# Modulated transformer block with windowed attention, gated convolution and feed-forward

A Trainium2 kernel in Tile, and a series of changes to it. Each change is traced through the code, then its result is given.

The kernel runs one conditioned transformer block over 1152 tokens in three chunks of 384: modulation and value projection, windowed attention for eight heads, a gated mix with a convolution, two layer norms and a squared-ReLU feed-forward. Most fp32 matmul operands are split into a high part (a ScalarE copy into F32R) and a low part (a subtract), and most products are three matmuls accumulated in a PSUM bank. Most weights pass through `Ring` objects, which load raw blocks by DMA, split them into `whi` and `wlo` slots and hand them to TensorE in order. Smaller work is queued in `jobs`, `bg` and `later` and issued between matmuls. Tile derives the semaphores and the slot releases from the accesses, while `tc.manual_schedule()` keeps the engine streams in the order of the code.

## The inputs

The reference program's inputs, by name, type and shape:

~~~text
x_prompt: float32 [1, 128, 1024]
x_sample: float32 [1, 1024, 1024]
cache_k: float32 [1, 1, 8, 128, 64]
cache_v: float32 [1, 1, 8, 128, 64]
c: float32 [1, 1024]
c_ctx: float32 [1024]
w_mod: float32 [1, 1024, 6144]
b_mod: float32 [1, 6144]
w_in: float32 [1, 1024, 5120]
rpb: float32 [1, 8, 15, 31]
conv_w: float32 [1, 3, 512]
conv_b: float32 [1, 512]
w_attn_proj: float32 [1, 512, 1024]
w_conv_proj: float32 [1, 512, 1024]
w_o: float32 [1, 1024, 1024]
ln1_g: float32 [1, 1024]
ln1_b: float32 [1, 1024]
w1: float32 [1, 1024, 4096]
b1: float32 [1, 4096]
w2: float32 [1, 4096, 1024]
b2: float32 [1, 1024]
ln2_g: float32 [1, 1024]
ln2_b: float32 [1, 1024]
~~~

## The kernel

This version passes the check below. Parts that the changes do not touch are left out, as marked.

~~~python
from collections import deque
from contextlib import ExitStack
import numpy as np
import concourse.bacc as bacc
import concourse.bass as bass
import concourse.tile as tile
from concourse import mybir
from concourse.bass_utils import run_bass_kernel_spmd
F32 = mybir.dt.float32
F32R = mybir.dt.float32r
BF16 = mybir.dt.bfloat16
AF = mybir.ActivationFunctionType
ALU = mybir.AluOpType
P = 128
D = 1024
KB = D // P
NLAT = 1024
NCTX = 128
NTOK = NLAT + NCTX
CH = 384
NCH = NTOK // CH
H = 8
HD = 64
NF = 32
ROWS = 16
GW = 64
WR = 8
WC = 16
ALPHA = 2.0 ** 0.25
EPS = 1e-5
NEG = -1e30
SCALE = HD ** -0.5
WCOL = (0, 8, 24, 32)
MOFF = (16, 8, 8, 0)
CTYPE = (0, 1, 1, 2)
QPIECES = (((0, 0, 0, 6),), ((0, 6, 0, 2), (1, 0, 128, 4)), ((1, 4, 0, 4), (0, 0, 256, 0)))
def tail_len(c):
    return 5 if c == NCH - 1 else 2
# ... lines 39 to 54 left out
class Ring:
    def __init__(self, nc, pool, name, seq, raw_bufs, bufs):
        self.nc, self.pool, self.name, self.seq = nc, pool, name, seq
        self.raw_bufs, self.bufs = raw_bufs, bufs
        self.raw, self.parts = {}, {}
        self.nload = self.nhi = self.nlo = self.nuse = 0
        self.given = {}
        self.more = None
    def extend(self, pool):
        self.more = pool, self.nload, self.nhi
    def tile(self, dtype, tag, i, bufs, kind):
        name = f"{self.name}{kind}{i}"
        if self.more and (i - self.more[1 if kind == "r" else 2]) % (bufs + 1) == bufs:
            return self.more[0].tile([P, 1024], dtype, tag=tag, name=name, bufs=1)
        return self.pool.tile([P, 1024], dtype, tag=tag, name=name, bufs=bufs)
    def load_to(self, n):
        n = min(n, len(self.seq), self.nlo + self.raw_bufs + (1 if self.more else 0))
        while self.nload < n:
            ap, w = self.seq[self.nload]
            t = self.tile(F32, "wraw", self.nload, self.raw_bufs, "r")
            self.nc.sync.dma_start(t[:, :w], ap)
            self.raw[self.nload] = t
            self.nload += 1
    def split_hi(self):
# ... lines 79 to 85 left out
        else:
            hi = self.tile(F32R, "whi", i, self.bufs, "h")
            lo = self.tile(F32R, "wlo", i, self.bufs, "l")
        self.nc.scalar.copy(hi[:, :w], self.raw[i][:, :w])
        self.parts[i] = (hi, lo)
        self.nhi += 1
    def split_lo(self, engine=None):
        i = self.nlo
        if i >= len(self.seq):
            return
        if self.nhi == i:
            self.split_hi()
        w = self.seq[i][1]
        hi, lo = self.parts[i]
        engine = engine or self.nc.vector
        engine.tensor_tensor(out=lo[:, :w], in0=self.raw.pop(i)[:, :w], in1=hi.bitcast(F32)[:, :w], op=ALU.subtract)
        self.nlo += 1
    def split_to(self, n):
        while self.nlo < min(n, len(self.seq)):
            self.split_lo()
    def take(self, ahead=1):
        i = self.nuse
        self.nuse += 1
        self.split_to(i + 1)
        r = self.parts.pop(i)
        self.split_to(i + 1 + ahead)
        self.load_to(len(self.seq))
        return r
def build(nc, aps, outs):
    tc_ctx = tile.TileContext(nc)
    with tc_ctx as tc, ExitStack() as ctx, tc.manual_schedule():
        emit(nc, tc, ctx, aps, outs)
def emit(nc, tc, ctx, aps, outs):
    def pool_on(stack, name, side="left", space=None, bufs=1):
        kw = {"space": space} if space is not None else {"side": side, "reuse_waits": "tile"}
        return stack.enter_context(tc.tile_pool(name=name, bufs=bufs, **kw))
    mm = nc.tensor.matmul
# ... lines 123 to 126 left out
    def f32(t):
        return t.bitcast(F32)
# ... lines 129 to 131 left out
    def bank(i):
        nbank[0] += 1
        return psum.tile([P, 512], F32, tag=f"b{i}", name=f"ps{nbank[0]}")
# ... lines 135 to 153 left out
    for c in range(NCH):
# ... lines 155 to 159 left out
        seq += [(aps["w2"][f], 1024) for f in range(NF - nt, NF)]
    ring = Ring(nc, ringp, "w", seq, 2, 3)
    n_act = [0]
    def act_chunk():
        n_act[0] += 1
        hi = actp.tile([P, KB, CH], F32R, tag="ahi", name=f"ahi{n_act[0]}", bufs=NCH)
        lo = actp.tile([P, KB, CH], F32R, tag="alo", name=f"alo{n_act[0]}", bufs=NCH)
        return hi, lo
    def split(hi, lo, src, eng="act"):
        if eng == "act":
            nc.scalar.copy(hi, src)
        else:
            pl.tensor_scalar(out=hi, in0=src, scalar1=1.0, scalar2=None, op0=ALU.mult)
        vec.tensor_tensor(out=lo, in0=src, in1=f32(hi), op=ALU.subtract)
    ident = const.tile([P, P], F32, name="ident")
    ones = const.tile([P, 2], F32, name="ones")
    vec.memset(ones, 1.0)
    eps = const.tile([P, 1], F32, name="eps")
    vec.memset(eps, EPS)
    cs = const.tile([P, KB, 2], F32, name="cs")
    dma(cs, aps["cs"])
    sil = const.tile([P, KB, 2], F32, name="sil")
    sil4 = const.tile([P, KB, 4], F32R, name="sil4")
    bcol = const.tile([P, KB, 2, 2], F32, name="bcol")
    mcol = const.tile([P, KB, 2, 2], F32, name="mcol")
    sel = const.tile([4, 2], F32, name="sel")
    cwb = const.tile([P, 4, 4], F32, name="cwb")
    b1c = const.tile([P, NF], F32, name="b1c")
    m2col = const.tile([P, 2, 2, KB], F32, name="m2col")
    vd = dram.tile([NTOK, H * HD], F32, name="vd")
    modd = dram.tile([2, 4 * D], F32, name="modd")
    h = [act_chunk() for _ in range(NCH)]
    def slices(lo, hi):
        r = []
        t = lo
        while t < hi:
            c, o = divmod(t, CH)
            w = min(CH - o, hi - t)
            r.append((c, o, t - lo, w))
            t += w
        return r
    with ExitStack() as s0:
        p0 = pool_on(s0, "p0", side="right")
        act(sil, cs, AF.Sigmoid)
        vec.tensor_tensor(out=sil, in0=cs, in1=sil, op=ALU.mult)
        nc.scalar.copy(sil4[:, :, 0:2], sil)
        vec.tensor_tensor(out=sil4[:, :, 2:4], in0=sil, in1=f32(sil4)[:, :, 0:2], op=ALU.subtract)
        xts, rows = {}, {}
        ring.given[0] = (p0.tile([P, 1024], F32R, name="wv0h"), p0.tile([P, 1024], F32R, name="wv0l"))
        mring = Ring(nc, p0, "m", [(aps["wma"][j, i], 1024) for j in range(KB) for i in range(2)], 4, 3)
        def load_x(j):
            xts[j] = p0.tile([P, NTOK], F32, tag="xt", name=f"xt{j}", bufs=3)
            dma(xts[j], aps["xt"][j])
        def split_m(j):
            if j < KB:
                mring.split_lo()
                mring.split_lo(pl)
        def gemv(j):
            b = bank(6)
            for i in range(2):
                w = mring.take(ahead=0)
                for k in range(KB // 2):
                    for q in range(2):
                        mm(b[0:4, :256], lhsT=sil4[:, i * 4 + k], rhs=w[q][:, k * 256:(k + 1) * 256],
                           start=i == 0 and k == 0 and q == 0, stop=i == 1 and k == 3 and q == 1)
            rows[j] = p0.tile([4, 256], F32, tag="rows", name=f"rows{j}", bufs=2)
            nc.scalar.copy(rows[j], b[0:4, :256])
        def modulate(j):
            b = bank(7)
            for g in range(2):
                mm(b[:, 2 * g:2 * g + 2], lhsT=rows[j][:, g * P:(g + 1) * P], rhs=sel, start=True, stop=True)
            vec.tensor_tensor(out=mcol[:, j].rearrange("p a b -> p (a b)"), in0=b[:, 0:4],
                              in1=bcol[:, j].rearrange("p a b -> p (a b)"), op=ALU.add)
            hf = p0.tile([P, NTOK], F32, tag="hf", name=f"hf{j}", bufs=2)
            x = xts.pop(j)
            for cond, s_ in ((0, slice(0, NLAT)), (1, slice(NLAT, NTOK))):
                vec.tensor_scalar(out=hf[:, s_], in0=x[:, s_], scalar1=mcol[:, j, 1, cond:cond + 1],
                                  scalar2=mcol[:, j, 0, cond:cond + 1], op0=ALU.mult, op1=ALU.add)
            for c in range(NCH):
                split(h[c][0][:, j], h[c][1][:, j], hf[:, c * CH:(c + 1) * CH])
        mring.load_to(2)
        load_x(0)
        dma(bcol, aps["bcol"])
        dma(sel, aps["sel"])
        ring.load_to(1)
        mring.load_to(4)
        load_x(1)
        split_m(0)
        mring.load_to(6)
        load_x(2)
        gemv(0)
        split_m(1)
        vec.tensor_scalar(out=bcol[:, :, 1], in0=bcol[:, :, 1], scalar1=1.0, scalar2=None, op0=ALU.add)
        wvp = []
        def v_mm(b, t, kb, first, last):
            (c, o, _, _), = slices(t * P, (t + 1) * P)
            whi, wlo = wvp[kb // 2]
            half = slice((kb % 2) * 512, (kb % 2) * 512 + 512)
            mm(b, lhsT=h[c][0][:, kb, o:o + P], rhs=whi[:, half], start=first, stop=False)
            mm(b, lhsT=h[c][0][:, kb, o:o + P], rhs=wlo[:, half], start=False, stop=False)
            mm(b, lhsT=h[c][1][:, kb, o:o + P], rhs=whi[:, half], start=False, stop=last)
        def v_out(b, t):
            vt = p0.tile([P, 512], F32, tag="vt", name=f"vt{t}", bufs=3)
            if t % 2:
                vec.tensor_copy(vt, b)
            else:
                nc.scalar.copy(vt, b)
            dma(vd[t * P:(t + 1) * P], vt)
            if t == 8:
                dma(outs["nv"], vt)
        NV = 6
        vb = [bank(i) for i in range(NV)]
        def v_all(j):
            for t in range(NV):
                v_mm(vb[t], t, j, j == 0, j == KB - 1)
        for j in range(KB):
            if j + 1 < KB:
                gemv(j + 1)
            modulate(j)
            if j % 2 == 0:
                wvp.append(ring.take(ahead=0))
            split_m(j + 2)
            mring.load_to(2 * (j + 4))
            if j >= 1:
                v_all(j - 1)
            if j + 3 < KB:
                load_x(j + 3)
            if j == 1:
                dma(ident, aps["ident"])
                dma(cwb, aps["cwb"])
                dma(b1c, aps["b1c"])
        v_all(KB - 1)
        for t in range(NV):
            v_out(vb[t], t)
        for t in range(NV, 9):
            b = bank(t - NV + 6 if t < 8 else 0)
            for kb in range(KB):
                v_mm(b, t, kb, kb == 0, kb == KB - 1)
            v_out(b, t)
    def chunk_mm(b, w, c, kbs=KB, woff=0, src=None, first=True, last=True):
        hi, lo = w
        a = src or h[c]
        n = kbs
        for kb in range(n):
            ws = slice(woff + kb * P, woff + (kb + 1) * P)
            mm(b[:, :CH], lhsT=hi[:, ws], rhs=a[0][:, kb, :], start=first and kb == 0, stop=False)
            yield
            mm(b[:, :CH], lhsT=hi[:, ws], rhs=a[1][:, kb, :], start=False, stop=False)
            yield
            mm(b[:, :CH], lhsT=lo[:, ws], rhs=a[0][:, kb, :], start=False, stop=last and kb == n - 1)
            yield
    def run(g):
        for _ in g:
            pass
    with ExitStack() as s2:
        p2 = pool_on(s2, "p2", side="right")
        mask = p2.tile([P, 6, 384], BF16, name="mask")
        kl = p2.tile([P, NTOK + NCTX], F32R, name="kl")
        bms = [p2.tile([P, 512], F32, name=f"bm{i}") for i in range(2)]
        for b_ in bms:
            pl.memset(b_, 0.0)
        for i, tag in enumerate(("pth", "ptl", "pth")):
            mt = p2.tile([P, 2, 384], F32, tag=tag, name=f"mt{i}", bufs=2)
            dma(mt, aps["masks"][i])
            pl.tensor_copy(mask[:, 2 * i:2 * i + 2], mt)
        qk = {}
        dbank = [0]
        def next_dense():
            dbank[0] = (dbank[0] + 1) % 3
            return bank(dbank[0])
        jobs = []
        def flush_act():
            todo, jobs[:] = jobs[:], []
            for fa_, _ in todo:
                fa_()
            return [fd for _, fd in todo]
        def flush_all():
            for fd in flush_act():
                fd()
        def dense_qk(hh):
            ck = p2.tile([P, NCTX], F32, tag="ck", name=f"ck{hh}", bufs=2)
            dma(ck, aps["ck"][hh])
            w = ring.take(ahead=0)
            qs = p2.tile([P, NTOK], F32R, tag="qs", name=f"qs{hh}", bufs=2)
            kh = p2.tile([P, NTOK + NCTX], F32R, tag="kh", name=f"kh{hh}", bufs=2)
            ev = slice(0, 64) if hh % 2 == 0 else slice(64, 128)
            od = slice(64, 128) if hh % 2 == 0 else slice(0, 64)
            qk[hh] = (qs, kh, ev)
            def pieces(c, b):
                for a, r0, o, nr in QPIECES[c]:
                    if nr:
                        src = b[0:64, o:o + nr * GW].rearrange("p (r c q) -> p r c q", c=4, q=16)
                        yield (src,) + tuple(x[:, :NLAT].rearrange("p (a c r q) -> p a r c q", a=2, c=4, r=8)
                                             [:, a, r0:r0 + nr] for x in (qs[ev], qs[od], f32(qs)[ev]))
                    else:
                        yield b[0:64, o:o + NCTX], qs[ev, NLAT:], qs[od, NLAT:], f32(qs)[ev, NLAT:]
            def qk_act(c, b):
                sl = slice(c * CH, (c + 1) * CH)
                if c == 1:
                    nc.scalar.copy(kh[:, NTOK:], ck)
                nc.scalar.copy(kh[64:128, sl], b[64:128, :CH])
                for src, dh, _, _ in pieces(c, b):
                    nc.scalar.copy(dh, src)
                if c == NCH - 1:
                    kf = p2.tile([P, NCTX], F32, tag="kf", name=f"kf{hh}", bufs=1)
                    nc.scalar.copy(kf[64:128], b[64:128, CH - NCTX:CH])
                    dma(outs["nk"][hh], kf[64:128])
            def qk_vec(c, b):
                sl = slice(c * CH, (c + 1) * CH)
                if c == 1:
                    vec.tensor_tensor(out=kl[ev, NTOK:], in0=ck[ev], in1=f32(kh)[ev, NTOK:], op=ALU.subtract)
                for src, _, dl, dhf in pieces(c, b):
                    vec.tensor_tensor(out=dl, in0=src, in1=dhf, op=ALU.subtract)
                vec.tensor_tensor(out=kl[ev, sl], in0=b[64:128, :CH], in1=f32(kh)[64:128, sl], op=ALU.subtract)
                vec.tensor_copy(kh[0:64, sl], f32(kh)[64:128, sl])
            for c in range(NCH):
                b = next_dense()
                yield from chunk_mm(b, w, c)
                jobs.append((lambda c=c, b=b: qk_act(c, b), lambda c=c, b=b: qk_vec(c, b)))
        ga0 = g0p.tile([P, NTOK + 4], F32, tag="t", name="ga0", bufs=1)
        def dense_ga0():
            w = ring.take(ahead=0)
            for c in range(NCH):
                b = next_dense()
                yield from chunk_mm(b, w, c)
                jobs.append((lambda c=c, b=b: nc.scalar.copy(ga0[:, c * CH:(c + 1) * CH], b[:, :CH]), lambda: None))
        E = {}
        def load_E(hh):
            t = p2.tile([P, 16, 48], F32, tag="E", name=f"E{hh}", bufs=2)
            for r in range(8):
                dma(t[r * 16:(r + 1) * 16], aps["rp"][hh][:, 7 - r:23 - r, :])
            E[hh] = t
        def scale_E(hh):
            act(E[hh], E[hh], AF.Copy, scale=1.0 / SCALE)
# ... lines 394 to 396 left out
        def load_v(i):
            if i >= len(pairs):
                return
            hh, c = pairs[i]
            hs = slice(hh * HD, (hh + 1) * HD)
            t = p2.tile([P, 4, HD], F32, tag="vraw", name=f"vraw{i}", bufs=3)
            if c < 4:
                for r in range(4):
                    dma(t[r * 32:(r + 1) * 32], vgrid[r][WCOL[c]:WCOL[c] + 32, :, hs])
            else:
                dma(t[:, 0], vd[NLAT:NTOK, hs])
            vraw[i] = t
        vc_cache = {}
        def split_v(i):
            if i >= len(pairs):
                return
            c = pairs[i][1]
            t = vraw.pop(i)
            n = 4 if c < 4 else 1
            w = p2.tile([P, 4, 2, HD], F32R, tag="vw", name=f"vw{i}", bufs=3)
            vw[i] = w
            jobs.append((lambda: nc.scalar.copy(w[:, :n, 0], t[:, :n]),
                         lambda: vec.tensor_tensor(out=w[:, :n, 1], in0=t[:, :n], in1=f32(w)[:, :n, 0],
                                                   op=ALU.subtract)))
        def load_cv(hh):
            t = p2.tile([P, HD], F32, tag="cvraw", name=f"cvraw{hh}", bufs=1)
            dma(t, aps["cv"][hh])
            vc_cache[hh] = t
        def split_cv(hh):
            t = vc_cache[hh]
            w = p2.tile([P, 2, HD], F32R, tag="cv", name=f"cv{hh}", bufs=2)
            vc_cache[hh] = w
            jobs.append((lambda: nc.scalar.copy(w[:, 0], t),
                         lambda: vec.tensor_tensor(out=w[:, 1], in0=t, in1=f32(w)[:, 0], op=ALU.subtract)))
        units = []
        for hh in range(H):
            for c in range(4):
                units += [(hh, c, 0), (hh, c, 1)]
            units.append((hh, 4, 0))
        S, PT = {}, {}
        def bias(n):
            if n >= len(units):
                return
            hh, c, a = units[n]
            if c == 4:
                return
            bm = bms[n % 2]
            j0 = 4 - 4 * a
            m0 = MOFF[c]
            pl.tensor_tensor(out=bm[:, :384].rearrange("p (j m) -> p j m", j=12),
                             in0=E[hh][:, j0:j0 + 12, m0:m0 + 32],
                             in1=mask[:, a * 3 + CTYPE[c]].rearrange("p (j m) -> p j m", j=12), op=ALU.add)
        def q_ap(t, c, a):
            o = NLAT if c == 4 else a * 512 + c * P
            return t[:, o:o + P]
        def k_ap(t, c, a):
            return t[:, :NLAT].rearrange("p (r q) -> p r q", q=GW)[:, 4 * a:4 * a + 12, WCOL[c]:WCOL[c] + 32]
        def scores(n):
# ... lines 455 to 457 left out
            s = p2.tile([P, 512], F32, tag="s", name=f"s{n}", bufs=2)
            st = p2.tile([P, 4], F32, tag="st", name=f"st{n}", bufs=4)
# ... lines 460 to 482 left out
        def transposes(n):
# ... lines 484 to 489 left out
            if a == 0:
                PT[hh, c] = (p2.tile([P, 1024], F32R, tag="pth", name=f"pth{n}", bufs=2),
                             p2.tile([P, 1024], F32R, tag="ptl", name=f"ptl{n}", bufs=2))
# ... lines 493 to 495 left out
        attnT = [mA.tile([P, NTOK], F32, tag="m", name=f"attnT{p}") for p in range(4)]
        def pv(i):
# ... lines 498 to 507 left out
            else:
# ... lines 509 to 512 left out
                for g in range(4):
                    for x in (ph, pl_):
                        last = g == 3 and x is pl_
                        if g == 0:
                            mm(ob[:, :P], lhsT=w[:, g], rhs=x[:, :P], start=False, stop=False)
                        elif g == 3:
                            mm(ob[:, P:256], lhsT=w[:, g], rhs=x[:, 512 + 256:512 + 384], start=False, stop=last)
                        else:
# ... lines 521 to 523 left out
                n = 256
                dst = attnT[hh // 2][hs, :NLAT].rearrange("p (r q) -> p r q", q=GW)[:, :, 16 * c:16 * c + 16]
            tmp = p2.tile([P, 256], F32, tag="otmp", name=f"otmp{i}", bufs=2)
            i0, i1 = ob[0:64, :n], tmp[0:64, :n]
            if c < 4:
                i0 = i0.rearrange("p (r q) -> p r q", q=16)
                i1 = i1.rearrange("p (r q) -> p r q", q=16)
            jobs.append((lambda: nc.scalar.copy(tmp[0:64, :n], ob[64:128, :n]),
                         lambda: vec.tensor_tensor(out=dst, in0=i0, in1=i1, op=ALU.add)))
        load_E(0)
        for i in range(3):
            load_v(i)
        run(dense_qk(0))
        load_cv(0)
        split_cv(0)
        for i in range(3):
            split_v(i)
            load_v(i + 3)
        scale_E(0)
        bias(0)
        filler = None
        done_pairs = 0
        def adv(n):
            for _ in range(n):
                if next(filler, 1) == 1:
                    return
        for n in range(len(units) + 2):
            if n < len(units):
                hh, c, a = units[n]
                k = n % 9
                if k == 0:
                    if filler is not None:
                        run(filler)
                    flush_all()
                    filler = dense_qk(hh + 1) if hh + 1 < H else dense_ga0()
                    if hh + 1 < H:
                        load_E(hh + 1)
                bias(n + 1)
                scores(n)
                if k == 4:
                    jobs.append((ring.split_hi, lambda: None))
                if k == 6:
                    jobs.append((lambda: None, ring.split_lo))
                if k == 2 and hh + 1 < H:
                    load_cv(hh + 1)
                if k == 5 and hh + 1 < H:
                    split_cv(hh + 1)
                    scale_E(hh + 1)
            adv(4)
            if 1 <= n <= len(units):
                transposes(n - 1)
            adv(4)
            if n >= 2:
                hh, c, a = units[n - 2]
                if a == 1 or c == 4:
                    pv(done_pairs)
                    if n >= len(units):
                        flush_all()
                    split_v(done_pairs + 3)
                    load_v(done_pairs + 6)
                    done_pairs += 1
        run(filler)
        flush_all()
    mB = pool_on(ctx, "mB", bufs=4)
    acp = pool_on(s3, "acp", side="right", bufs=8)
    tp = pool_on(s3, "tp", side="right", bufs=2)
    gp = pool_on(s3, "gp", side="right")
    dbank = [0]
    def next_bank():
        dbank[0] = (dbank[0] + 1) % 6
        return bank(dbank[0])
    bg, later = deque(), deque()
    def background(n):
        for _ in range(n):
            if bg:
                bg.popleft()()
            elif later:
                later.popleft()()
    def gemv_rest():
        ones_r = gp.tile([P, 2], F32R, name="ones_r")
        nc.scalar.copy(ones_r, ones)
        for g in range(8):
            st = {}
            def start(g=g, st=st):
                st["acc"] = gp.tile([P, 2, 512], F32, tag="acc", name=f"acc{g}", bufs=1)
            def load(g, k, st):
                t = gp.tile([P, 512], F32, tag="wmb", name=f"wmb{g}_{k}", bufs=3)
                dma(t, aps["wmb"][g, k])
                st[k] = t
            def step(g=g, k=0, st=st):
                if k == 0:
                    start(g, st)
                    load(g, 0, st)
                if k + 1 < KB:
                    load(g, k + 1, st)
                t = st.pop(k)
                for cond in range(2):
                    a = st["acc"][:, cond]
                    if k == 0:
                        vec.tensor_scalar(out=a, in0=t, scalar1=sil[:, 0, cond:cond + 1], scalar2=None, op0=ALU.mult)
                    else:
                        vec.scalar_tensor_tensor(out=a, in0=t, scalar=sil[:, k, cond:cond + 1], in1=a,
                                                 op0=ALU.mult, op1=ALU.add)
            def end(g=g, st=st):
                br = gp.tile([1, 512], F32, tag="brow", name=f"brow{g}", bufs=1)
                dma(br, aps["brow"][g])
                st["br"] = br
            def cut(cond, g=g, st=st):
                hi = gp.tile([P, 512], F32R, tag="wmb", name=f"acch{g}_{cond}", bufs=3)
                lo = gp.tile([P, 512], F32R, tag="wmb", name=f"accl{g}_{cond}", bufs=3)
                split(hi, lo, st["acc"][:, cond])
                st["hl"] = hi, lo
            def total(cond, g=g, st=st):
                    hi, lo = st["hl"]
                    br = st["br"]
                    b = bank(6 + cond)
                    mm(b[0:2], lhsT=ones_r, rhs=hi, start=True, stop=False)
                    mm(b[0:2], lhsT=ones_r, rhs=lo, start=False, stop=True)
                    ro = gp.tile([1, 512], F32, tag="mrow", name=f"mrow{g}_{cond}", bufs=1)
                    vec.tensor_tensor(out=ro, in0=b[0:1], in1=br, op=ALU.add)
                    dma(modd[cond:cond + 1, g * 512:(g + 1) * 512], ro)
            for k in range(KB):
                bg.append(lambda k=k, step=step: step(k=k))
            bg.append(end)
            for cond in range(2):
                bg.append(lambda cond=cond, f=cut: f(cond))
                bg.append(lambda cond=cond, f=total: f(cond))
# ... lines 651 to 654 left out
    def conv_split(i, src):
        hi = acp.tile([P, NTOK], F32R, tag="ac", name=f"ach{len(ac)}_{i}")
        lo = acp.tile([P, NTOK], F32R, tag="ac", name=f"acl{len(ac)}_{i}")
        return hi, lo
# ... lines 659 to 663 left out
    def proj_mm(b, w, parts, c, woff=0):
        hi, lo = w
        for kb in range(4):
            ws = slice(woff + kb * P, woff + (kb + 1) * P)
            cs_ = slice(c * CH, (c + 1) * CH)
            mm(b[:, :CH], lhsT=hi[:, ws], rhs=parts[kb][0][:, cs_], start=kb == 0, stop=False)
            mm(b[:, :CH], lhsT=hi[:, ws], rhs=parts[kb][1][:, cs_], start=False, stop=False)
            mm(b[:, :CH], lhsT=lo[:, ws], rhs=parts[kb][0][:, cs_], start=False, stop=kb == 3)
    def csl(c):
        return slice(c * CH, (c + 1) * CH)
    act(ga0[:, :NTOK], ga0[:, :NTOK], AF.Sigmoid)
    sgs[0] = ga0
    def attn_gate(j):
        w = ring.take()
        sg = tp.tile([P, NTOK + 4], F32, tag="t", name=f"sga{j}")
        for c in range(NCH):
            b = next_bank()
            run(chunk_mm(b, w, c))
            act(sg[:, csl(c)], b[:, :CH], AF.Sigmoid)
            background(1)
        sgs[j] = sg
    def attn_proj(j):
        w = ring.take()
        pool = mB if j < 4 else mA
        mix[j] = pool.tile([P, NTOK], F32, tag="m", name=f"mix{j}")
        sg = sgs.pop(j)
        for c in range(NCH):
            b = next_bank()
            proj_mm(b, w, at, c)
            vec.tensor_tensor(out=mix[j][:, csl(c)], in0=b[:, :CH], in1=sg[:, csl(c)], op=ALU.mult)
            background(1)
# ... lines 695 to 699 left out
    LZ = 1
    CZ = 2 + NLAT
    for i in range(4):
        w = ring.take()
        cg = g0p.tile([P, NTOK + 4], F32, tag="t", name=f"cg{i}", bufs=1)
# ... lines 705 to 710 left out
        z = tp.tile([P, NTOK + 4], F32, tag="t", name=f"z{i}")
# ... lines 712 to 721 left out
        y = tp.tile([P, NTOK + 4], F32, tag="t", name=f"y{i}")
# ... lines 723 to 739 left out
    def conv_merge(b, sg, j, c):
        vec.tensor_tensor(out=sg[:, csl(c)], in0=b[:, :CH], in1=sg[:, csl(c)], op=ALU.mult)
        pl.tensor_tensor(out=mix[j][:, csl(c)], in0=mix[j][:, csl(c)], in1=sg[:, csl(c)], op=ALU.add)
    for j in range(6):
        w = ring.take()
        sg = tp.tile([P, NTOK + 4], F32, tag="t", name=f"sgc{j}")
# ... lines 746 to 761 left out
    sg6 = tp.tile([P, NTOK + 4], F32, tag="t", name="sgc6")
    sg7 = tp.tile([P, NTOK + 4], F32, tag="t", name="sgc7")
# ... lines 764 to 788 left out
    def tmp(pool, shape, tag, bufs):
        tmp_n[0] += 1
        return pool.tile(shape, F32, tag=tag, name=f"{tag}{tmp_n[0]}", bufs=bufs)
    def row(pool, name, ap):
        t = pool.tile([P, D], F32, name=name)
        dma(t, ap.partition_broadcast(P))
        return t
# ... lines 796 to 802 left out
    HALVES = (slice(0, 512), slice(512, 1024))
    def norm(t, gr, br, out, done=None):
        m = tmp(fp, [P, 4], "bag", 6)
        def stats():
            s_ = tmp(fp, [P, 2, 6], "bst", 2)
            for i in range(2):
                vec.bn_stats(out=s_[:, i], in_=t[:, HALVES[i]])
            vec.bn_aggr(out=m[:, 0:2], in_=s_.rearrange("p a b -> p (a b)"))
        def scale():
            act(m[:, 2:3], m[:, 1:2], AF.Sqrt, bias=eps[:, 0:1])
            vec.reciprocal(m[:, 2:3], m[:, 2:3])
            vec.tensor_scalar(out=m[:, 3:4], in0=m[:, 0:1], scalar1=m[:, 2:3], scalar2=-1.0, op0=ALU.mult,
                              op1=ALU.mult)
        def apply():
            act(t, t, AF.Identity, scale=m[:, 2:3], bias=m[:, 3:4])
            pl.tensor_tensor(out=t, in0=t, in1=gr, op=ALU.mult)
        def last():
            vec.tensor_tensor(out=out, in0=t, in1=br, op=ALU.add)
            if done:
                done()
        return [stats, scale, apply, last]
    def weave(lists):
        a, b, c = lists
        return [a[0], a[1], b[0], a[2], b[1], c[0], b[2], c[1], a[3], c[2], b[3], lambda: None, c[3]]
    x1 = {}
    h2 = {}
    h2_done = set()
    xks = {}
    def ln1_first(t, ps):
        cond = 1 if t == 8 else 0
        xk = xks.pop(t)
        r = tmp(fp, [P, D], "lnt", 3)
        for i in range(2):
            vec.tensor_tensor(out=r[:, HALVES[i]], in0=ps[i], in1=g1[cond][:, HALVES[i]], op=ALU.mult)
        pool, tag = ((mB, "m") if t < 4 else (mA, "m")) if t < 8 else (x9, "x9")
        x1[t] = pool.tile([P, D], F32, tag=tag, name=f"x1_{t}")
        vec.scalar_tensor_tensor(out=r, in0=xk, scalar=ALPHA, in1=r, op0=ALU.mult, op1=ALU.add)
        return norm(r, ln1g, ln1b, x1[t])
    def make_h2(c, kb):
        def go():
            if kb == 0:
                h2[c] = act_chunk()
            b = bank(6 + kb % 2)
            for i in range(3):
                nc.tensor.transpose(b[:, i * P:(i + 1) * P], x1[3 * c + i][:, kb * P:(kb + 1) * P], ident)
            f = tmp(fp, [P, CH], "rt", 2)
            for cond, o, w in (((0, 0, CH),) if c < 2 else ((0, 0, 256), (1, 256, P))):
                act(f[:, o:o + w], b[:, o:o + w], AF.Identity, scale=m2col[:, cond, 1, kb:kb + 1],
                    bias=m2col[:, cond, 0, kb:kb + 1])
            split(h2[c][0][:, kb], h2[c][1][:, kb], f)
            if kb == KB - 1:
                h2_done.add(c)
        return go
    def token_mm(banks, a, i, w, first, last, kb=None):
        ts_ = slice(i * P, (i + 1) * P)
        ah, al = (a[0][:, kb, ts_], a[1][:, kb, ts_]) if kb is not None else (a[0][:, ts_], a[1][:, ts_])
        for half in range(2):
            mm(banks[half], lhsT=ah, rhs=w[0][:, HALVES[half]], start=first, stop=False)
            mm(banks[half], lhsT=ah, rhs=w[1][:, HALVES[half]], start=False, stop=False)
        for half in range(2):
            mm(banks[half], lhsT=al, rhs=w[0][:, HALVES[half]], start=False, stop=last)
    def load_xk(c):
        for t in range(3 * c, 3 * c + 3):
            xks[t] = r1.tile([P, D], F32, tag="xk", name=f"xk{t}", bufs=3)
            dma(xks[t], aps["xk"][t])
    load_xk(0)
    for c in range(NCH):
        banks = [[bank(2 * i), bank(2 * i + 1)] for i in range(3)]
        for kb in range(KB - 2):
            w = ring.take(ahead=2)
            for i in range(3):
                token_mm(banks[i], mixc[c], i, w, kb == 0, False, kb)
                background(1)
        wl = [ring.take(ahead=1), ring.take(ahead=2)]
        parts = []
        for i in range(3):
            for q in range(2):
                token_mm(banks[i], mixc[c], i, wl[q], False, q == 1, KB - 2 + q)
            parts.append(ln1_first(3 * c + i, banks[i]))
            background(1)
        if c + 1 < NCH:
            load_xk(c + 1)
        bg.extend(weave(parts))
        later.extend(make_h2(c, kb) for kb in range(KB))
    s6 = ExitStack()
    rows2 = {}
    def open_r2():
        s5.close()
        r2 = pool_on(s6, "r2", side="right")
        rows2["g"] = [row(r2, f"g2_{cond}", modd[cond, 3 * D:4 * D]) for cond in range(2)]
        rows2["b"] = row(r2, "b2r", aps["b2"])
        rows2["ln2g"] = row(r2, "ln2g", aps["ln2g"])
        rows2["ln2b"] = row(r2, "ln2b", aps["ln2b"])
    def residual(t):
        def go():
            if t == 8:
                r = tmp(fp, [P, D], "lnt", 3)
                vec.tensor_tensor(out=r, in0=rows2["b"], in1=rows2["g"][1], op=ALU.mult)
                vec.tensor_tensor(out=rows2["b"], in0=rows2["b"], in1=rows2["g"][0], op=ALU.mult)
            else:
                r = rows2["b"]
            vec.scalar_tensor_tensor(out=x1[t], in0=x1[t], scalar=ALPHA, in1=r, op0=ALU.mult, op1=ALU.add)
        return go
    later.append(open_r2)
    later.extend([lambda: None] * 2)
    later.extend(residual(t) for t in (8, 0, 1, 2, 3, 4, 5, 6, 7))
    def w1_block(c, f, hold=None):
        w = ring.take(ahead=2)
        b = bank(6 + f % 2)
        run(chunk_mm(b, w, c, src=h2[c]))
        rt = tmp(fp, [P, CH], "rt", 2)
        act(rt, b[:, :CH], AF.Relu, bias=b1c[:, f:f + 1])
        vec.tensor_tensor(out=rt, in0=rt, in1=rt, op=ALU.mult)
        if hold is None:
            hi = fp.tile([P, CH], F32R, tag="fh", name=f"fh{c}_{f}", bufs=2)
            lo = fp.tile([P, CH], F32R, tag="fl", name=f"fl{c}_{f}", bufs=2)
        else:
            hi, lo = hold
        split(hi, lo, rt)
        return hi, lo
    def ln2_sum(t, ps, final=False):
        r = tmp(fp, [P, D], "lnt", 3)
        cond = 1 if t == 8 else 0
        for i in range(2):
            vec.tensor_tensor(out=r[:, HALVES[i]], in0=ps[i], in1=rows2["g"][cond][:, HALVES[i]], op=ALU.mult)
        return r
    def ln2_rest(t, r):
        q = norm(r, rows2["ln2g"], rows2["ln2b"], r, lambda: dma(outs["y"][t], r))
        def first():
            vec.tensor_tensor(out=r, in0=r, in1=x1[t], op=ALU.add)
            q[0]()
        return [first] + q[1:]
    def ln2_final(t, ps):
# ... lines 936 to 939 left out
        for i in range(2):
            hs = HALVES[i]
            vec.tensor_tensor(out=r[:, hs], in0=ps[i], in1=rows2["g"][cond][:, hs], op=ALU.mult)
            vec.tensor_tensor(out=r[:, hs], in0=r[:, hs], in1=x1[t][:, hs], op=ALU.add)
            vec.bn_stats(out=s_[:, i], in_=r[:, hs])
        vec.bn_aggr(out=m[:, 0:2], in_=s_.rearrange("p a b -> p (a b)"))
        act(m[:, 2:3], m[:, 1:2], AF.Sqrt, bias=eps[:, 0:1])
        vec.reciprocal(m[:, 2:3], m[:, 2:3])
# ... lines 948 to 950 left out
        for hs in HALVES:
            vec.tensor_tensor(out=r[:, hs], in0=r[:, hs], in1=rows2["ln2g"][:, hs], op=ALU.mult)
            vec.tensor_tensor(out=r[:, hs], in0=r[:, hs], in1=rows2["ln2b"][:, hs], op=ALU.add)
            dma(outs["y"][t][:, hs], r[:, hs])
    for c in range(NCH):
        final = c == NCH - 1
        nt = tail_len(c)
        while c not in h2_done:
            background(1)
        fa = {0: w1_block(c, 0)}
        for f in range(NF - nt):
            fa[f + 1] = w1_block(c, f + 1)
            background(1)
            if f == 0:
                banks = [[bank(2 * i), bank(2 * i + 1)] for i in range(3)]
            w = ring.take(ahead=2)
            a = fa.pop(f)
            for i in range(3):
                token_mm(banks[i], a, i, w, f == 0, False)
            if f % 2:
                background(1)
        if final:
            while bg or later:
                background(1)
            hold, keep = act_chunk(), act_chunk()
            first = len(seq) - nt
            for q in range(3):
                sl = slice(q * 1024, (q + 1) * 1024)
                ring.given[first + 2 + q] = tuple(x.rearrange("p a b -> p (a b)")[:, sl] for x in keep)
        for q, f in enumerate(range(NF - nt + 1, NF)):
            fa[f] = w1_block(c, f, tuple(x[:, q] for x in hold) if final else None)
        wl = [ring.take(ahead=2) for _ in range(nt)]
        sums = []
        for i in range(3):
# ... lines 985 to 988 left out
            else:
                sums.append(ln2_rest(3 * c + i, ln2_sum(3 * c + i, banks[i])))
        if not final:
            bg.extend(weave(sums))
    s6.close()
def kernel(**inputs):
    f = {k: np.asarray(v) for k, v in inputs.items()}
    def cont(a):
        return np.ascontiguousarray(a)
    tok = np.concatenate([f["x_sample"][0], f["x_prompt"][0]], axis=0)
    w_in = f["w_in"][0]
    def blocks(w, n):
        return cont(w.reshape(-1, P, n, P).transpose(2, 1, 0, 3).reshape(n, P, -1))
# ... lines 1002 to 1047 left out
    aps = {k: nc.dram_tensor(k, a.shape, F32, kind="ExternalInput").ap() for k, a in arrays.items()}
    outs = {
        "y": nc.dram_tensor("y", (9, P, D), F32, kind="ExternalOutput").ap(),
        "nk": nc.dram_tensor("nk", (H, HD, NCTX), F32, kind="ExternalOutput").ap(),
        "nv": nc.dram_tensor("nv", (NCTX, H * HD), F32, kind="ExternalOutput").ap(),
# ... lines 1053 to 1062 left out
~~~

## The check

Each version is built for the chip and then run in the instruction-level simulator with its race detector on. The run must end, and the outputs must be finite and agree with the reference within bounds. A version can fail by a data race (a PSUM bank conflict among them), a semaphore race, a deadlock, NaN or inf, wrong values, a read of memory that it has not written, or a refusal by the build. The simulator fills memory that was never written with NaN and refuses most reads of bytes that still belong to an earlier tile. Tile gives a tile its slot at its first write; tiles of one tag take their slots in the order in which the code first writes them, while other ready work may be reordered; a deadlock over slots is found when the kernel is built.

## Change 1, to the kernel above

~~~diff
--- before.py
+++ after.py
@@ -206,7 +206,7 @@
         vec.tensor_tensor(out=sil4[:, :, 2:4], in0=sil, in1=f32(sil4)[:, :, 0:2], op=ALU.subtract)
         xts, rows = {}, {}
         ring.given[0] = (p0.tile([P, 1024], F32R, name="wv0h"), p0.tile([P, 1024], F32R, name="wv0l"))
-        mring = Ring(nc, p0, "m", [(aps["wma"][j, i], 1024) for j in range(KB) for i in range(2)], 4, 3)
+        mring = Ring(nc, p0, "m", [(aps["wma"][j, i], 1024) for j in range(KB) for i in range(2)], 3, 4)
         def load_x(j):
             xts[j] = p0.tile([P, NTOK], F32, tag="xt", name=f"xt{j}", bufs=3)
             dma(xts[j], aps["xt"][j])
@@ -259,7 +259,7 @@
             mm(b, lhsT=h[c][0][:, kb, o:o + P], rhs=wlo[:, half], start=False, stop=False)
             mm(b, lhsT=h[c][1][:, kb, o:o + P], rhs=whi[:, half], start=False, stop=last)
         def v_out(b, t):
-            vt = p0.tile([P, 512], F32, tag="vt", name=f"vt{t}", bufs=3)
+            vt = p0.tile([P, 512], F32, tag="hf", name=f"vt{t}", bufs=2)
             if t % 2:
                 vec.tensor_copy(vt, b)
             else:
@@ -289,6 +289,7 @@
                 dma(cwb, aps["cwb"])
                 dma(b1c, aps["b1c"])
         v_all(KB - 1)
+        ring.split_to(5)
         for t in range(NV):
             v_out(vb[t], t)
         for t in range(NV, 9):
@@ -367,11 +368,11 @@
             def qk_vec(c, b):
                 sl = slice(c * CH, (c + 1) * CH)
                 if c == 1:
-                    vec.tensor_tensor(out=kl[ev, NTOK:], in0=ck[ev], in1=f32(kh)[ev, NTOK:], op=ALU.subtract)
+                    pl.tensor_tensor(out=kl[ev, NTOK:], in0=ck[ev], in1=f32(kh)[ev, NTOK:], op=ALU.subtract)
                 for src, _, dl, dhf in pieces(c, b):
                     vec.tensor_tensor(out=dl, in0=src, in1=dhf, op=ALU.subtract)
                 vec.tensor_tensor(out=kl[ev, sl], in0=b[64:128, :CH], in1=f32(kh)[64:128, sl], op=ALU.subtract)
-                vec.tensor_copy(kh[0:64, sl], f32(kh)[64:128, sl])
+                pl.tensor_copy(kh[0:64, sl], f32(kh)[64:128, sl])
             for c in range(NCH):
                 b = next_dense()
                 yield from chunk_mm(b, w, c)
@@ -416,8 +417,8 @@
             w = p2.tile([P, 4, 2, HD], F32R, tag="vw", name=f"vw{i}", bufs=3)
             vw[i] = w
             jobs.append((lambda: nc.scalar.copy(w[:, :n, 0], t[:, :n]),
-                         lambda: vec.tensor_tensor(out=w[:, :n, 1], in0=t[:, :n], in1=f32(w)[:, :n, 0],
-                                                   op=ALU.subtract)))
+                         lambda: pl.tensor_tensor(out=w[:, :n, 1], in0=t[:, :n], in1=f32(w)[:, :n, 0],
+                                                  op=ALU.subtract)))
         def load_cv(hh):
             t = p2.tile([P, HD], F32, tag="cvraw", name=f"cvraw{hh}", bufs=1)
             dma(t, aps["cv"][hh])
@@ -427,7 +428,7 @@
             w = p2.tile([P, 2, HD], F32R, tag="cv", name=f"cv{hh}", bufs=2)
             vc_cache[hh] = w
             jobs.append((lambda: nc.scalar.copy(w[:, 0], t),
-                         lambda: vec.tensor_tensor(out=w[:, 1], in0=t, in1=f32(w)[:, 0], op=ALU.subtract)))
+                         lambda: pl.tensor_tensor(out=w[:, 1], in0=t, in1=f32(w)[:, 0], op=ALU.subtract)))
         units = []
         for hh in range(H):
             for c in range(4):
@@ -533,8 +534,11 @@
         load_E(0)
         for i in range(3):
             load_v(i)
-        run(dense_qk(0))
         load_cv(0)
+        for _ in dense_qk(0):
+            if jobs:
+                flush_all()
+        flush_all()
         split_cv(0)
         for i in range(3):
             split_v(i)
@@ -563,7 +567,7 @@
                 if k == 4:
                     jobs.append((ring.split_hi, lambda: None))
                 if k == 6:
-                    jobs.append((lambda: None, ring.split_lo))
+                    jobs.append((lambda: None, lambda: ring.split_lo(pl)))
                 if k == 2 and hh + 1 < H:
                     load_cv(hh + 1)
                 if k == 5 and hh + 1 < H:
~~~

The change rebalances mring to three raw and four split buffers, puts vt under the hf tag, adds ring.split_to(5) before v_out, and moves several subtracts and copies to GpSimd with earlier flushes. Two things are to be checked: whether every operand of the moved pl operations lies in SBUF, and whether the whi and wlo slots that ring.split_to(5) writes can be released without waiting on work issued behind it.

In `qk_vec` the two moved operations touch `kl`, `ck` and `kh`; in `split_v` and `split_cv` they touch `w` and `t`. All are tiles of `p2`, and `ring.split_lo(pl)` works on the ring's SBUF tiles. Subtracts that read `src` or `b[64:128, :CH]` stay on `vec`. The Trainium skill's page on PSUM bars GpSimd from PSUM, and no moved operand lies there.

`Ring(nc, ringp, "w", seq, 2, 3)` gives `whi` three slots. Block 0 sits in `ring.given[0]`; blocks 1, 2 and 3 fill the three, and `wvp` keeps them for `v_mm` with t = 6, 7, 8. `ring.split_to(5)` issues block 4's `nc.scalar.copy(hi[:, :w], self.raw[i][:, :w])`, which waits for block 1's slot, last read by t = 8 at kb = 3. For t = 8 the code takes `bank(0)`, held by `vb[0]` until `v_out(vb[0], 0)` reads it with `nc.scalar.copy(vt, b)`. That copy stands behind block 4's copy in ScalarE's strict FIFO queue. Copy waits for slot, slot for matmul, matmul for bank, bank for a copy behind the first: a deadlock.

Verdict: it deadlocks.

Result: the version deadlocked.

~~~text
DeadlockException: Deadlock detected!
Tile wh4_659 (needed by I-661, InstTensorCopy from kernel.py::89) is waiting for a slot of tag 'whi' of pool 'ringp' (bufs=3); all of that tag's slots are held by wh1_326, wh2_460, wh3_586.
Tile ps25_737 (needed by I-738, InstMatmult from kernel.py::258) is waiting for a slot of tag 'b0' of pool 'psum' (bufs=1); all of that tag's slots are held by ps2_165.
If the tiles on a line above must be live at the same time, raise bufs= for their tag or give some of them another tag.
  line 1058, in kernel: build(nc, aps, outs)
  line 116, in build: with tc_ctx as tc, ExitStack() as ctx, tc.manual_schedule():
~~~

## Change 2, to the kernel above

~~~diff
--- before.py
+++ after.py
@@ -259,7 +259,7 @@
             mm(b, lhsT=h[c][0][:, kb, o:o + P], rhs=wlo[:, half], start=False, stop=False)
             mm(b, lhsT=h[c][1][:, kb, o:o + P], rhs=whi[:, half], start=False, stop=last)
         def v_out(b, t):
-            vt = p0.tile([P, 512], F32, tag="vt", name=f"vt{t}", bufs=3)
+            vt = p0.tile([P, 512], F32, tag="hf", name=f"vt{t}", bufs=2)
             if t % 2:
                 vec.tensor_copy(vt, b)
             else:
~~~

The change allocates the vt tiles of v_out under the tag hf with two buffers, in place of their own tag vt with three. Two things are to be checked: whether the last splits of hf6 and hf7 finish reading before vt0 and vt1 are written into those slots, and whether each vt stays intact until its DMAs to vd and outs["nv"] have read it.

`hf6` and `hf7` are the last of eight `hf` tiles and hold the tag's two slots, so `vt0` takes the slot of `hf6` and `vt1` that of `hf7`. Their readers are the `split` calls in `modulate(6)` and `modulate(7)`: three `nc.scalar.copy` and three `vec.tensor_tensor` each, all issued before `v_all(KB - 1)`. They write `h`, and need nothing from `v_out`. Tile releases a tile after all its accessors, so the first two `vt` writes wait only for work issued in front of them. A slot holds 1152 fp32 columns, `vt` needs 512, and both calls say `bufs=2`.

From t = 2 on, `vt{t}` takes the slot of `vt{t-2}`, read by `dma(vd[t * P:(t + 1) * P], vt)`. That DMA waits for the copy into its own tile, which is issued earlier, so no circle closes. Bank 0, needed by t = 8, is freed by `v_out(vb[0], 0)`, whose slot comes from `hf6`. `vt8` has two readers, the DMAs to `vd` and `outs["nv"]`; no tile of the tag follows it, and its release counts both transfers.

Verdict: it passes the check.

Result: the version passed the check.

## Change 3, to the kernel above

~~~diff
--- before.py
+++ after.py
@@ -955,7 +955,7 @@
     for c in range(NCH):
         final = c == NCH - 1
         nt = tail_len(c)
-        while c not in h2_done:
+        while c not in h2:
             background(1)
         fa = {0: w1_block(c, 0)}
         for f in range(NF - nt):
@@ -970,7 +970,7 @@
             if f % 2:
                 background(1)
         if final:
-            while bg or later:
+            while bg:
                 background(1)
             hold, keep = act_chunk(), act_chunk()
             first = len(seq) - nt
~~~

The change makes the feed-forward loop wait on h2 instead of h2_done, and drains only bg, not later, before the final chunk's hold and keep are allocated. Two things are to be checked: whether all KB make_h2 steps of chunk c have run when w1_block(c, 0) reads h2[c], and whether later is already empty when the final drain is reached.

The mixing loop makes 6 × 3 + 3 = 21 calls of `background(1)` per chunk. Tag `lnt` has three slots, so `ln1_first` for t = 5, reached after call 20 of chunk 1, can write only if `c[3]`, the thirteenth woven step of chunk 0, has been issued. The kernel above passes with this same loop, so `bg` is empty there, and call 21 takes a `make_h2` entry. Chunk 2's calls run 13 woven steps and eight entries of `later`, and `h2[0]` is complete before `w1_block(0, 0)`.

Pending then are 13 woven steps, no more than 7 + 8 `make_h2` entries, `open_r2`, two empty steps and nine residuals: 40 at most. Feed-forward chunk 0 makes 30 + 15 = 45 calls, so `h2[1]` and `h2[2]` are whole and `later` is empty before chunk 1 starts. After that, only `bg.extend(weave(sums))` adds work, 13 steps a time, against 45 calls in chunk 1 and 27 + 13 = 40 in chunk 2. Both queues are empty at the final drain, so the shorter condition leaves nothing behind.

Verdict: it passes the check.

Result: the version passed the check.

## Change 4, to the kernel above

~~~diff
--- before.py
+++ after.py
@@ -289,6 +289,8 @@
                 dma(cwb, aps["cwb"])
                 dma(b1c, aps["b1c"])
         v_all(KB - 1)
+        ring.split_to(5)
+        ring.load_to(len(seq))
         for t in range(NV):
             v_out(vb[t], t)
         for t in range(NV, 9):
@@ -318,11 +320,7 @@
         bms = [p2.tile([P, 512], F32, name=f"bm{i}") for i in range(2)]
         for b_ in bms:
             pl.memset(b_, 0.0)
-        for i, tag in enumerate(("pth", "ptl", "pth")):
-            mt = p2.tile([P, 2, 384], F32, tag=tag, name=f"mt{i}", bufs=2)
-            dma(mt, aps["masks"][i])
-            pl.tensor_copy(mask[:, 2 * i:2 * i + 2], mt)
-        qk = {}
+        qk, cks = {}, {}
         dbank = [0]
         def next_dense():
             dbank[0] = (dbank[0] + 1) % 3
~~~

The change adds ring.split_to(5) and a ring.load_to call after v_all(KB - 1), deletes the loop that loads and copies aps["masks"], and declares cks beside qk. Two things are to be checked: whether the whi and wlo slots that ring.split_to(5) writes can be released without waiting on work issued behind it, and whether mask is written before bias reads it.

After the take at j = 6, `nlo` is 4 and blocks 4 and 5 fill both `wraw` slots. Block 0 lies in `ring.given[0]`; blocks 1, 2 and 3 hold the three `whi` slots, and `v_mm` for t = 6, 7, 8 still reads them through `wvp`. `ring.split_to(5)` puts block 4's `nc.scalar.copy` ahead of every `v_out`, and it waits for block 1's slot, last read by t = 8. That pass takes `bank(0)`, held by `vb[0]` until `v_out(vb[0], 0)` runs `nc.scalar.copy(vt, b)`, behind block 4's copy in ScalarE's strict FIFO queue. The circle is closed. `ring.load_to(len(seq))` raises the limit to 5 + 2 = 7, so block 6's load waits for block 4's raw tile, which the stalled split must still read.

The deleted loop held `pl.tensor_copy(mask[:, 2 * i:2 * i + 2], mt)`, which filled `mask`, while `bias` still reads `mask` as `in1`. This second fault is a read of unwritten memory; the slot deadlock is found when the kernel is built.

Verdict: it deadlocks.

Result: the version deadlocked.

~~~text
DeadlockException: Deadlock detected!
Tile wr6_663 (needed by I-664, InstDMACopy from kernel.py::75) is waiting for a slot of tag 'wraw' of pool 'ringp' (bufs=2); all of that tag's slots are held by wr4_466, wr5_590.
Tile wh4_659 (needed by I-661, InstTensorCopy from kernel.py::89) is waiting for a slot of tag 'whi' of pool 'ringp' (bufs=3); all of that tag's slots are held by wh1_328, wh2_462, wh3_586.
Tile ps25_739 (needed by I-740, InstMatmult from kernel.py::258) is waiting for a slot of tag 'b0' of pool 'psum' (bufs=1); all of that tag's slots are held by ps2_167.
If the tiles on a line above must be live at the same time, raise bufs= for their tag or give some of them another tag.
  line 1052, in kernel: build(nc, aps, outs)
  line 116, in build: with tc_ctx as tc, ExitStack() as ctx, tc.manual_schedule():
~~~

## Change 5, on top of change 3

~~~diff
--- before.py
+++ after.py
@@ -592,13 +592,11 @@
     def next_bank():
         dbank[0] = (dbank[0] + 1) % 6
         return bank(dbank[0])
-    bg, later = deque(), deque()
+    bg = deque()
     def background(n):
         for _ in range(n):
             if bg:
                 bg.popleft()()
-            elif later:
-                later.popleft()()
     def gemv_rest():
         ones_r = gp.tile([P, 2], F32R, name="ones_r")
         nc.scalar.copy(ones_r, ones)
@@ -826,7 +824,6 @@
         return [a[0], a[1], b[0], a[2], b[1], c[0], b[2], c[1], a[3], c[2], b[3], lambda: None, c[3]]
     x1 = {}
     h2 = {}
-    h2_done = set()
     xks = {}
     def ln1_first(t, ps):
         cond = 1 if t == 8 else 0
@@ -850,8 +847,6 @@
                 act(f[:, o:o + w], b[:, o:o + w], AF.Identity, scale=m2col[:, cond, 1, kb:kb + 1],
                     bias=m2col[:, cond, 0, kb:kb + 1])
             split(h2[c][0][:, kb], h2[c][1][:, kb], f)
-            if kb == KB - 1:
-                h2_done.add(c)
         return go
     def token_mm(banks, a, i, w, first, last, kb=None):
         ts_ = slice(i * P, (i + 1) * P)
@@ -872,7 +867,8 @@
             w = ring.take(ahead=2)
             for i in range(3):
                 token_mm(banks[i], mixc[c], i, w, kb == 0, False, kb)
-                background(1)
+                if i:
+                    background(1)
         wl = [ring.take(ahead=1), ring.take(ahead=2)]
         parts = []
         for i in range(3):
@@ -883,7 +879,8 @@
         if c + 1 < NCH:
             load_xk(c + 1)
         bg.extend(weave(parts))
-        later.extend(make_h2(c, kb) for kb in range(KB))
+        bg.extend([lambda: None] * 2)
+        bg.extend(make_h2(c, kb) for kb in range(KB))
     s6 = ExitStack()
     rows2 = {}
     def open_r2():
@@ -903,9 +900,9 @@
                 r = rows2["b"]
             vec.scalar_tensor_tensor(out=x1[t], in0=x1[t], scalar=ALPHA, in1=r, op0=ALU.mult, op1=ALU.add)
         return go
-    later.append(open_r2)
-    later.extend([lambda: None] * 2)
-    later.extend(residual(t) for t in (8, 0, 1, 2, 3, 4, 5, 6, 7))
+    bg.append(open_r2)
+    bg.extend([lambda: None] * 2)
+    bg.extend(residual(t) for t in (8, 0, 1, 2, 3, 4, 5, 6, 7))
     def w1_block(c, f, hold=None):
         w = ring.take(ahead=2)
         b = bank(6 + f % 2)
~~~

The change merges later into bg, drops h2_done, adds two empty steps before each chunk's make_h2 entries, and skips background(1) when i is 0 in the mixing loop. Two things are to be checked: whether h2[c] is complete when w1_block(c, 0) reads it, and whether all norm steps of a chunk's weave(parts) that use an lnt tile are issued before ln1_first writes that slot again.

Each chunk of the mixing loop now makes 6 × 2 + 3 = 15 calls of `background(1)` and appends 13 + 2 + 8 = 23 entries to `bg`. Take `bg` as empty on entry; older entries would only delay the lnt releases counted below. Chunk 1's 15 calls run chunk 0's 13 woven steps and two empty ones, and chunk 2's first eight run `make_h2(0, kb)`. So `h2[0]` is complete before `w1_block(0, 0)`, and feed-forward chunk 0, with 45 calls, passes the entries of `h2[1]` and `h2[2]`.

Tag `lnt` has three slots. After chunk 1 they hold `r` of t = 3, 4 and 5, each read last by its `last` step, at places 9, 11 and 13 of `weave`. Before `ln1_first` for t = 6, chunk 2 makes 12 calls: eight go to `make_h2`, and four run `a[0], a[1], b[0], a[2]`. The new `r` is written by `vec.tensor_tensor`, which needs a slot that a `last` step must free, and the first of these in `bg` is `a[3]`. `a[3]` is also a `vec.tensor_tensor`, issued later in VectorE's strict FIFO queue. The write waits for `last`, and `last` stands behind the write: a deadlock.

Verdict: it deadlocks.

Result: the version deadlocked.

~~~text
DeadlockException: Deadlock detected!
Tile lnt26_8525 (needed by I-8526, InstTensorTensor from kernel.py::833) is waiting for a slot of tag 'lnt' of pool 'fp' (bufs=3); all of that tag's slots are held by lnt10_8223, lnt12_8242, lnt14_8260.
Tile wr84_8580 (needed by I-8581, InstDMACopy from kernel.py::75) is waiting for a slot of tag 'wraw' of pool 'ringp' (bufs=2); all of that tag's slots are held by wr81_8475, wr83_8511.
If the tiles on a line above must be live at the same time, raise bufs= for their tag or give some of them another tag.
  line 1051, in kernel: build(nc, aps, outs)
  line 116, in build: with tc_ctx as tc, ExitStack() as ctx, tc.manual_schedule():
~~~

## Change 6, to the kernel above

~~~diff
--- before.py
+++ after.py
@@ -177,7 +177,7 @@
     eps = const.tile([P, 1], F32, name="eps")
     vec.memset(eps, EPS)
     cs = const.tile([P, KB, 2], F32, name="cs")
-    dma(cs, aps["cs"])
+    nc.scalar.dma_start(cs, aps["cs"])
     sil = const.tile([P, KB, 2], F32, name="sil")
     sil4 = const.tile([P, KB, 4], F32R, name="sil4")
     bcol = const.tile([P, KB, 2, 2], F32, name="bcol")
@@ -206,14 +206,14 @@
         vec.tensor_tensor(out=sil4[:, :, 2:4], in0=sil, in1=f32(sil4)[:, :, 0:2], op=ALU.subtract)
         xts, rows = {}, {}
         ring.given[0] = (p0.tile([P, 1024], F32R, name="wv0h"), p0.tile([P, 1024], F32R, name="wv0l"))
-        mring = Ring(nc, p0, "m", [(aps["wma"][j, i], 1024) for j in range(KB) for i in range(2)], 4, 3)
+        mring = Ring(nc, p0, "m", [(aps["wma"][j, i], 1024) for j in range(KB) for i in range(2)], 4, 4)
         def load_x(j):
-            xts[j] = p0.tile([P, NTOK], F32, tag="xt", name=f"xt{j}", bufs=3)
+            xts[j] = mA.tile([P, NTOK], F32, tag="m", name=f"xt{j}")
             dma(xts[j], aps["xt"][j])
         def split_m(j):
             if j < KB:
                 mring.split_lo()
-                mring.split_lo(pl)
+                mring.split_lo(vec if j < 2 else pl)
         def gemv(j):
             b = bank(6)
             for i in range(2):
@@ -232,7 +232,8 @@
                               in1=bcol[:, j].rearrange("p a b -> p (a b)"), op=ALU.add)
             hf = p0.tile([P, NTOK], F32, tag="hf", name=f"hf{j}", bufs=2)
             x = xts.pop(j)
-            for cond, s_ in ((0, slice(0, NLAT)), (1, slice(NLAT, NTOK))):
+            for cond, s_ in ((0, slice(0, CH)), (0, slice(CH, 2 * CH)), (0, slice(2 * CH, NLAT)),
+                             (1, slice(NLAT, NTOK))):
                 vec.tensor_scalar(out=hf[:, s_], in0=x[:, s_], scalar1=mcol[:, j, 1, cond:cond + 1],
                                   scalar2=mcol[:, j, 0, cond:cond + 1], op0=ALU.mult, op1=ALU.add)
             for c in range(NCH):
~~~

The change issues the cs load from ScalarE, gives mring four split buffers, places xt in mA under tag m, uses vec for the early second split, and divides the hf computation into four slices. Two things are to be checked: whether the four slices write every column of hf with the right condition, and whether mA's m slots are released by modulate before later xt and attnT tiles need them.

The slices are columns 0:384, 384:768 and 768:1024 with cond 0, and 1024:1152 with cond 1. They abut, change condition at `NLAT` and end at `NTOK`. Each uses `mcol[:, j, 1, cond:cond + 1]` as factor and `mcol[:, j, 0, cond:cond + 1]` as addend. `split` for c = 2 reads 768:1152, the last two slices, and Tile tracks both writes. Every column is written once, with its own condition.

`x1[4]` to `x1[7]` are also `mA` tiles of tag `m`, and `residual(4)` reads `x1[4]` after chunk 2's `last` steps have written `x1[6]` and `x1[7]`. The kernel above passes with these four live together, so the tag has four slots or more. `load_x(j + 3)` follows `modulate(j)`, whose four `vec.tensor_scalar` are the readers of `xt{j}`; no more than three `xt` tiles are unread at one time. The last is read in `modulate(7)`, issued before any write to `attnT`, and those reads need nothing from attention. The slots come free. `act(sil, cs, AF.Sigmoid)` waits for the `cs` load through Tile whichever queue issues it.

Verdict: it passes the check.

Result: the version passed the check.

## Change 7, on top of change 2

~~~diff
--- before.py
+++ after.py
@@ -289,6 +289,7 @@
                 dma(cwb, aps["cwb"])
                 dma(b1c, aps["b1c"])
         v_all(KB - 1)
+        ring.split_to(5)
         for t in range(NV):
             v_out(vb[t], t)
         for t in range(NV, 9):
~~~

The change adds ring.split_to(5) between v_all(KB - 1) and the first v_out calls, so that block 4 of ring is split earlier. Two things are to be checked: whether the whi and wlo slots that block 4 takes can be released without waiting on v_mm calls issued after the split, and whether block 4's raw tile has been loaded when it is split.

`Ring(nc, ringp, "w", seq, 2, 3)` gives `whi` three slots. Block 0 sits in `ring.given[0]`, so blocks 1, 2 and 3, taken at j = 2, 4 and 6, fill all three. `wvp` keeps them, and `v_mm` reads each again for t = 6, 7 and 8, after the new line. `ring.split_to(5)` calls `split_hi` for block 4, whose `nc.scalar.copy(hi[:, :w], self.raw[i][:, :w])` waits for block 1's slot. The last reader there is t = 8 at kb = 3. t = 8 takes `bank(0)`, which `vb[0]` holds until `v_out(vb[0], 0)` reads it. As 0 is even, that read is `nc.scalar.copy(vt, b)`, behind block 4's copy in ScalarE's strict FIFO queue. So block 4's copy waits for a slot, the slot for the matmuls of t = 8, these for bank 0, and bank 0 for a copy behind block 4's. No step can move.

Block 4's raw tile is present: the take at j = 4 leaves `nlo` at 3, and `load_to` then goes to 3 + 2 = 5, blocks 0 to 4. The data is there and only the slot is missing; the build finds a deadlock.

Verdict: it deadlocks.

Result: the version deadlocked.

~~~text
DeadlockException: Deadlock detected!
Tile wh4_659 (needed by I-661, InstTensorCopy from kernel.py::89) is waiting for a slot of tag 'whi' of pool 'ringp' (bufs=3); all of that tag's slots are held by wh1_328, wh2_462, wh3_586.
Tile ps25_737 (needed by I-738, InstMatmult from kernel.py::258) is waiting for a slot of tag 'b0' of pool 'psum' (bufs=1); all of that tag's slots are held by ps2_167.
If the tiles on a line above must be live at the same time, raise bufs= for their tag or give some of them another tag.
  line 1055, in kernel: build(nc, aps, outs)
  line 116, in build: with tc_ctx as tc, ExitStack() as ctx, tc.manual_schedule():
~~~
